# A change to a kernel

A Trainium2 kernel in raw Bass. Each change is traced through the code before it is run; then its result is given, and at the end why.

## The inputs

From the reference program:

~~~python
D_MODEL = 1024
BATCH = 1
SEQ = 256
DEPTH = 1
N_MEM = 256
EPS = 1e-6
MIX_WIDTH = D_MODEL
M_HEADS = 4
M_WIDTH = MIX_WIDTH // 2
M_DV = M_WIDTH // M_HEADS
M_DK = M_DV // 2
CONV_K = 4
CHUNK = 64
F_BIAS_LO = 3.0
F_BIAS_HI = 6.0
A_HEADS = 4
A_DV = 128
A_WIDTH = A_HEADS * A_DV
Q_LORA = 256
KV_LORA = 128
NOPE_DIM = 128
ROPE_DIM = 64
A_QK = NOPE_DIM + ROPE_DIM
ROPE_THETA = 10000.0
Q_BLOCK = 128
IN_SPLITS = (M_WIDTH, M_WIDTH, M_WIDTH, M_HEADS, M_HEADS, Q_LORA, KV_LORA, ROPE_DIM)
IN_COLS = sum(IN_SPLITS)
X_HEADS = 4
X_HD = 128
X_WIDTH = X_HEADS * X_HD
D_FF = 4 * D_MODEL
N_META = 16
ATT_HEADS = 8
ATT_KV_HEADS = 2
ATT_HEAD_DIM = 64
WINDOW = 128
WINDOW_CHUNKS = WINDOW // CHUNK
GLA_HEADS = 4
GLA_DK = 64
GLA_DV = 128
GLA_GATE_RANK = 16
GLA_GATE_TEMP = 16.0
D_FF_2 = 2816
ATT_Q = ATT_HEADS * ATT_HEAD_DIM
ATT_KV = ATT_KV_HEADS * ATT_HEAD_DIM
GLA_QK = GLA_HEADS * GLA_DK
GLA_V = GLA_HEADS * GLA_DV
_drawn_inputs = setup_inputs
def setup_inputs(seed=0):
    out = dict(first_inputs(seed))
    for name, value in second_inputs(seed + 1).items():
        if name != "x":
            out[name + "_2"] = value
    return out
def setup_inputs(seed=0):
    import zlib
    import numpy as np
    out = dict(_drawn_inputs(seed))
    spreads = {}
    factors = {'conv_b': 5.226,
     'b_igate': 64.0,
     'm_out_g': 7.969,
     'cq_norm_g': 5.137,
     'ckv_norm_g': 3.007,
     'qk_norm_q': 4.508,
     'qk_norm_k': 5.397,
     'a_out_g': 4.573,
     'norm_x_g': 8.0,
     'norm_mem_g': 8.0,
     'xq_norm_g': 8.0,
     'xk_norm_g': 8.0,
     'norm_ffn_g': 3.607,
     'ffn1_norm_2': 8.0,
     'mix_norm_2': 7.394,
     'gla_gate_b_2': 6.749,
     'gla_out_norm_2': 29.878,
     'att_sinks_2': 8.0,
     'ffn2_norm_2': 33.053}
    for name, (base, spread) in spreads.items():
        noise = np.random.default_rng([zlib.crc32(name.encode()), seed]).standard_normal(out[name].shape)
        drawn = base * np.exp(spread * noise) if base else spread * noise
        out[name] = __import__('jax').numpy.asarray(drawn.astype(out[name].dtype))
    for name, factor in factors.items():
        out[name] = (out[name] * factor).astype(out[name].dtype)
    return out
~~~

## The kernel

This version passes the check below. Parts that the changes do not touch are left out, as marked.

~~~python
from contextlib import ExitStack
import numpy as np
import concourse.bass as bass
from concourse import mybir
from concourse.alu_op_type import AluOpType as ALU
F32 = mybir.dt.float32
F32R = mybir.dt.float32r
I32 = mybir.dt.int32
ACT = mybir.ActivationFunctionType
AX = mybir.AxisListType.X
P = 128
D = 1024
EPS = 1e-6
T1 = 256
T2 = 272
NMETA = 16
# ... lines 17 to 20 left out
NRAW = 6
NHL = 4
SL = 4 * T2
# ... lines 24 to 44 left out
VEC = {}
# ... lines 46 to 52 left out
def constants():
# ... lines 54 to 67 left out
    for t in range(2):
# ... lines 69 to 76 left out
        d[:, o:o + len(keys)] = np.where(seen, dist, np.float32(1e33))
    put("dist", d)
    same = (r[:, None] // 64 == r[None, :] // 64) & (r[:, None] <= r[None, :])
    put("gmask", np.concatenate([same, same], 1).astype(np.float32))
    s = np.ones((1, T2), np.float32)
    s[0, 0] = 0
    s[0, 16::64] = 0
    put("scan", np.repeat(s, P, 0))
    inv = (np.float32(1.0) / (np.float32(10000.0) ** (np.arange(0, 64, 2, dtype=np.float32) / np.float32(64))))
    put("invf", np.concatenate([inv, inv, inv, inv]).astype(np.float32)[:, None])
    put("shift", np.repeat(np.float32([0, 0.25]), 64)[:, None])
    put("turn", np.repeat(np.float32([0, 0.25 * TWO_PI]), 64)[:, None])
    put("sign", np.concatenate([-np.ones(32), np.ones(32)]).astype(np.float32)[:, None])
    put("eps", np.full((P, 1), EPS, np.float32))
    put("one", np.ones((P, 1), np.float32))
    sel = np.zeros((4, 512), np.float32)
    for h in range(4):
        sel[h, 128 * h:128 * h + 128] = 1
    put("sel", sel)
# ... lines 96 to 112 stand in the diff
        self.count, self.value, self.known, self.sems = {}, {}, None, {}
    def up(self, name, *keys, by=1):
        n = self.count.get(name, 0) + by
        self.count[name] = n
        for key in keys:
            self.value[name, key] = n
        return self.sems.get(name), by
    def at(self, name, key):
        return self.sems.get(name), 1 if self.known is None else self.known[name, key]
# ... lines 122 to 127 left out
class Gemm:
    def __init__(self, K, groups, order=None, lead=0, plain=0):
        self.K, self.groups, self.lead, self.plain = K, groups, lead, plain
        self.numbers = list(range(K // P))
        self.by_place = order or self.numbers
    def width(self, g):
        return sum(c for _, _, _, c in self.groups[g][0])
    def units(self, g):
        per = min(self.K // P, SLOT // self.width(g))
        order = self.numbers if g < self.plain else self.by_place
        first = [[k] for k in order[:self.lead]]
        return first + [order[i:i + per] for i in range(self.lead, len(order), per)]
def columns(w, n, width=512, r0=0):
    per = width // P
    return [([(w, r0, width * g, width)], [(128 * j, 128, per * g + j) for j in range(per)])
            for g in range(n // width)]
# ... lines 144 to 148 left out
    return [([(w, 0, c, 512)], [(128 * j, 128, (n, j0 + j)) for j in range(4)]) for n, j0, c in named]
def same_place(n):
    pairs = [(8 * i + j, 8 * i + j + 4) for i in range((n + 7) // 8) for j in range(4) if 8 * i + j + 4 < n]
# ... lines 152 to 159 stand in the diff
    "memv": Gemm(D, [([("wkv_x", 0, 512, 512)], [(128 * j, 128, ("mv", j)) for j in range(4)])]),
    "uq": Gemm(256, [([("w_uq", 0, 384 * g, 384)],
                      [(192 * h, 128, ("qn", 2 * g + h)) for h in range(2)]
                      + [(192 * h + 128, 64, ("qr", 2 * g + h)) for h in range(2)]) for g in range(2)]),
    "ukv": Gemm(128, [([("w_ukv", 0, 0, 1024)], [(256 * h, 128, ("kn", h)) for h in range(4)])]),
    "w_out": Gemm(D, columns("w_out", D), OUT_ORDER),
    "wq_x": Gemm(D, columns("wq_x", 512)),
    "wo_x": Gemm(512, columns("wo_x", D)),
    "ff1a": Gemm(D, [([("w_ff1", 0, 512 * g, 512)], [(128 * j, 128, 4 * g + j) for j in range(4)])
                     for g in range(4)]),
    "ff1b": Gemm(D, [([("w_ff1", 0, 2048 + 512 * g, 512)], [(128 * j, 128, 4 * g + j) for j in range(4)])
                     for g in range(4)]),
    "ff2a": Gemm(2048, columns("w_ff2", D)),
    "ff2b": Gemm(2048, columns("w_ff2", D, r0=2048)),
    "sw1": Gemm(D, swiglu_columns("ffn1_w_gate_2", "ffn1_w_up_2"), same_place(8), plain=1),
    "dn1": Gemm(FF2, columns("ffn1_w_down_2", D), same_place(22)),
    "in2": Gemm(D, [([("w_in_2", 0, 2304, 16), ("w_in_2", 0, 768, 256)],
# ... lines 177 to 180 left out
    "gvr": Gemm(D, wide("w_in_2", (("gv", 0, 1280), ("gr", 0, 1792))), same_place(8), plain=1),
    "gab": Gemm(D, wide("w_in_2", (("ga", 0, 2320), ("ga", 4, 2832), ("gb", 0, 3344), ("gb", 4, 3856))), same_place(8)),
    "branch": Gemm(512, [([(n, 0, 512 * g, 512)], [(128 * j, 128, (kind, 4 * g + j)) for j in range(4)])
                         for g in range(2) for n, kind in (("w_branch_att_2", "a"), ("w_branch_gla_2", "b"))]),
    "out2": Gemm(D, columns("w_out_2", D)),
    "sw2": Gemm(D, swiglu_columns("ffn2_w_gate_2", "ffn2_w_up_2")),
# ... lines 187 to 192 stand in the diff
    "sw1": lambda tag: tag[1] if tag[0] == "u" else None, "sw2": lambda tag: tag[1] if tag[0] == "u" else None,
    "branch": lambda tag: tag[1] if tag[0] == "b" else None,
}
def first_columns(name, g, i):
    ks, width = GEMM[name].units(g)[i], GEMM[name].width(g)
    skew = {"sw1": 0, "dn1": 0, "in2": g == 2, "gvr": g, "gab": 1}.get(name)
    at, shift = [], 0
    for n, k in enumerate(ks):
        while skew is not None and (n * width // 16 + shift - k - skew) % 4:
            shift += 1
        at.append(n * width + 16 * shift)
# ... lines 204 to 206 left out
def split_blocks(parts, half, name, g, i):
    at, width = first_columns(name, g, i), GEMM[name].width(g)
    step = at[1] - at[0] if len(at) > 1 else width
    assert all(a == at[0] + n * step for n, a in enumerate(at)) and at[0] + len(at) * step <= PITCH
    return parts[:, half, at[0]:at[0] + len(at) * step].rearrange("p (k c) -> p k c", c=step)[:, :, 0:width]
def streamed_after(name, k):
    if name in ("small", "uv", "o"):
        return [("first_split", k)]
# ... lines 215 to 227 left out
class Plan:
    def __init__(self):
        self.steps, self.loads, self.did = [], [], set()
        self.unit, self.half, self.half_before, self.unit_last = {}, {}, {}, {}
# ... lines 232 to 258 left out
        self.unit[name, g, i] = v
# ... lines 260 to 263 left out
    def gemm(self, name, parts=None):
        gm, late = GEMM[name], None
        for g, (_, tiles) in enumerate(gm.groups):
            if parts is not None and g not in parts:
                continue
            units = gm.units(g)
            for i in range(len(units)):
                for k in units[i]:
# ... lines 272 to 276 left out
                for j, (_, _, tag) in enumerate(tiles):
                    if i == 0:
                        yield from self.until(banks=1)
                        self.take("gemm", name, tag)
                    self.step("tile", name, g, i, j)
# ... lines 282 to 288 stand in the diff
                        if name == "o":
                            yield from self.until(("mem_split", 7))
                        if name == "memk":
                            yield from self.until(("rope", "k"), ("latent_split", 2))
                        if name == "w_out":
                            yield from self.until(("evac", "o", 0, 3), ("rstd_sum", "mem"))
# ... lines 295 to 298 left out
                        self.step("evac", name, g, j)
# ... lines 300 to 309 left out
        for _ in range(n):
# ... lines 311 to 335 left out
    def rstd(self, tag, *after):
# ... lines 337 to 343 left out
    def norm(self, tag, after, scaled=True):
        n = 1 if tag == "kr" else 2
        if tag in ("kr", "qr"):
            yield from self.until(("zeroed", "squares"))
        for i in range(n):
            yield from self.until(*after(i))
            self.step("norm_square", tag, i)
            yield True
        for i in range(n):
            yield from self.until(banks=1)
            self.take("norm", tag, i)
            self.step("norm_sum", tag, i)
            yield True
        for i in range(n):
            self.step("norm_rs", tag, i)
            self.leave("norm", tag, i)
            yield True
            if scaled:
                self.step("scaled", tag, i)
                yield True
# ... lines 364 to 395 left out
    def first_block(self):
        self.weave({
# ... lines 398 to 405 left out
            "W": self.gemm("w_out"), "x": self.rstd("x", ("evac", "w_out", 1, 3)), "Q": self.gemm("wq_x"),
            "k": self.norm("kx", lambda i: [("evac", "memk", 0, 2 * i + 1), ("y_split", "mla", 3),
                                           ("y_split", "mlstm", 3)]),
            "l": self.norm("qx", lambda i: [("evac", "wq_x", 0, 2 * i + 1), ("y_split", "mla", 3)]),
# ... lines 410 to 420 left out
    def swiglu(self, i):
        sw = self.gemm(f"sw{i}")
        self.run(sw, 12)
        self.run(self.rstd(f"f{i}"))
        self.run(sw)
        self.run(self.gemm(f"dn{i}"))
# ... lines 427 to 432 stand in the diff
    def zeros(self):
        for name in ("gates", "squares", "key", "queries", "mlstm"):
            self.step("zeroed", name)
            yield True
    def first_squares(self):
        for k in range(8):
            yield from self.until(("first_split", k))
            self.step("first_square", k)
            yield True
        yield from self.rstd("mix")
# ... lines 443 to 448 left out
    def mem_splits(self):
# ... lines 450 to 454 left out
        yield from self.rstd("mem")
    def mem_values(self):
        for i in range(2):
            yield from self.single("mem_turned", i, after=[("evac", "memv", 0, 3), ("y_split", "mlstm", 3)],
                                   banks=1)
    def mla_latent(self):
        yield from self.until(("evac", "small", 0, 1), ("evac", "small", 0, 2), ("evac", "small", 0, 3))
        self.step("latent_square")
        yield True
        yield from self.until(banks=1)
# ... lines 465 to 469 left out
        yield True
        for i in range(3):
# ... lines 472 to 478 stand in the diff
    def mla_products(self):
        yield from self.gemm("uq")
# ... lines 481 to 483 left out
        for j in range(4):
# ... lines 485 to 487 left out
            self.step("evac", "ukv", 0, j)
# ... lines 489 to 509 left out
        before = [("scores", tag, h - 1)] * (h >= 1) + [("turn", tag, h - 2)] * (h >= 2)
# ... lines 511 to 564 left out
        yield from self.until(banks=1)
# ... lines 566 to 588 left out
        before = [("mlstm_scores", h - 1)] * (h >= 1) + [("mlstm_values", h - 2)] * (h >= 2)
# ... lines 590 to 602 left out
        yield from self.until(banks=2)
# ... lines 604 to 631 left out
        for _ in range(4):
# ... lines 633 to 673 left out
        before = [("window_scores", h - 1)] * (h >= 1) + [("window_turn", h - 2)] * (h >= 2)
# ... lines 675 to 706 left out
        for kind in ("ga", "gb"):
# ... lines 708 to 713 left out
def views(t):
    def S(i, a=0, b=SL, rows=P):
        return t["S"][0:rows, i * SL + a:i * SL + b]
    def cst(name, rows=P, a=0, b=None):
        o, w = CST[name]
        return t["cst"][0:rows, o + a:o + (w if b is None else b)]
    def vec(name, i=0, rows=P):
        o, _ = VEC[name]
        return t["vec"][0:rows, o + i:o + i + 1]
    return S, cst, vec
def norm_tiles(t, tag):
    S, _, _ = views(t)
# ... lines 726 to 740 left out
def attention_tiles(t, tag):
    S, _, _ = views(t)
# ... lines 743 to 751 left out
    at = SL * (k // 4) + n * (k % 4) if name in ("Y", "YL") else n * k
# ... lines 753 to 767 left out
def pe_program(e, t, plan, ev):
    at, up = ev.at, ev.up
    S, cst, vec = views(t)
    ident = cst("ident")
    GT = t["GT"]
# ... lines 773 to 867 left out
    def tile(name, g, i, j):
        gm = GEMM[name]
        units = gm.units(g)
        v, width = plan.unit[name, g, i], gm.width(g)
# ... lines 872 to 879 left out
        ps = bank(use) if i == 0 else t["ps"][plan.bank[use]]
        over, freed = i == len(units) - 1, j == len(gm.groups[g][1]) - 1
        for n, k in enumerate(units[i]):
# ... lines 883 to 892 left out
        keys = [("tile", name, tag)] * over + [("unit", v)] * freed
# ... lines 894 to 896 left out
            keys = [("tile", name, tag)]
        if keys:
# ... lines 899 to 905 stand in the diff
            e.wait_ge(*at("in_early", 0))
# ... lines 907 to 915 stand in the diff
            return
        e.wait_ge(*at("sum", (tag, 7)))
        e.matmul(pb, cst("ones"), t["ACC"][:, 0:n], start=True, stop=True).then_inc(*up("rstd_sum", tag))
    def norm_sum(tag, i):
        rows, sq = norm_tiles(t, tag)[3:5]
        a, z = norm_part(t, tag, i)
        pb = bank(("norm", tag, i))[:, 0:z - a]
        if rows < P:
            e.wait_ge(*at("in_cst", 0))
        e.wait_ge(*at("norm_square", (tag, i)))
        e.matmul(pb, cst("ones" if rows == P else "ones64"), sq[:, a:z], start=True, stop=True).then_inc(
# ... lines 927 to 933 left out
    def latent_values(i):
        v = plan.unit["ukv", 0, 0]
        half = plan.half[v]
        wh, wl = (rows4(t[n][:, a, 0:1024])[:, :, 128:256] for n, a in (("wh", half), ("wl", low_half(half))))
        ps = bank(("latent_values", i))
# ... lines 939 to 943 left out
    def scores(tag, h):
        pairs, _, _, n0, _ = attention_tiles(t, tag)
        ps = bank(("scores", tag, h))
        if tag == "mla":
            e.wait_ge(*at("scaled", ("qn", 1)))
            e.wait_ge(*at("scaled", ("kn", 1)))
            e.wait_ge(*at("rope", "q"))
            e.wait_ge(*at("rope", "k"))
        else:
            e.wait_ge(*at("scaled", ("qx", h // 2)))
            e.wait_ge(*at("scaled", ("kx", 1)))
# ... lines 955 to 959 left out
    def turn(tag, h):
        _, _, _, n0, blocks = attention_tiles(t, tag)
        pr = t["PR"][:, h % 2, 0:n0 + 256]
        ps = bank(("turn", tag, h))
# ... lines 964 to 967 left out
    def values(tag, h):
        _, V, _, _, _ = attention_tiles(t, tag)
        PT = t["PT"][:, h % 2]
        ps = bank(("values", tag, h))
# ... lines 972 to 983 left out
    def gate_sums():
# ... lines 985 to 987 left out
        e.matmul(pf, cst("ident", P, 4, 8), GT[:, 0, :], start=True, stop=True).then_inc(*up("gate_sums", 0))
# ... lines 989 to 1007 left out
        ps = bank(("mlstm_qk", h, 0))[:, 0:256]
# ... lines 1009 to 1020 left out
        ps = bank(("mlstm_scores", h, 1))
# ... lines 1022 to 1105 left out
        ps, o = bank(("window_scores", h)), T2 * (2 * (h // 4) + h % 2)
# ... lines 1107 to 1115 left out
        ps = bank(("window_turn", h, 0))
# ... lines 1117 to 1120 left out
        ps = bank(("window_turn", h, 1))
# ... lines 1122 to 1127 left out
        ps = bank(use) if h % 2 == 0 else t["ps"][plan.bank[use]]
# ... lines 1129 to 1149 left out
def unit_parts(t, plan, v):
    name, g, i = plan.loads[v]
    nk, width = len(GEMM[name].units(g)[i]), GEMM[name].width(g)
    raw = t["raw"][:, v % NRAW, 0:nk * width].rearrange("p (k c) -> p k c", k=nk)
    half = plan.half[v]
    return raw, split_blocks(t["wh"], half, name, g, i), split_blocks(t["wl"], low_half(half), name, g, i)
def act_program(e, t, plan, ev):
    at, up = ev.at, ev.up
    S, cst, vec = views(t)
    X, G, ACC, GT = t["X"], t["G"], t["ACC"], t["GT"]
    G4 = lambda i: GT[0:4, i, :]
    MEM = t["S"][:, 11 * SL:11 * SL + 2048]
# ... lines 1162 to 1168 left out
    def silu_tables():
        tables("silu_and_others")
    def split(v):
# ... lines 1172 to 1184 stand in the diff
                e.wait_ge(*at("rstd_sum", SUM_BEFORE[stage]))
            e.activation(ACC[:, 0:n], src, ACT.Square).then_inc(*up("square", (stage, k)))
        else:
            if k >= 3:
                e.wait_ge(*at("sum", (stage, k - 2)))
# ... lines 1190 to 1195 stand in the diff
            if k == k0:
                e.wait_ge(*at(f"in_x{i}", 0))
        e.activation(part(t, "U", k, T1), X[:, k, NMETA:T2], ACT.Identity,
                     scale=vec("gmix", k)).then_inc(*up("u_hi", ("mix", k)))
    def first_square(k):
        square("mix", k, X[:, k, NMETA:T2])
    def rstd(tag):
        exp_tables()
        n = T2 if tag in ("f1", "mix2") else T1
        out = (t["RM"] if tag == "mem" else t["RS"])[:, 0:n]
        pb = t["ps"][plan.bank["rstd", tag]][:, 0:n]
# ... lines 1207 to 1215 left out
        elif tag in ("mix2", "fin"):
            e.wait_ge(*at("evacuated", ({"mix2": "sw1", "fin": "sw2"}[tag], ("u", 21))))
        elif tag == "f2":
            e.wait_ge(*at("evacuated", ("gab", ("gb", 7))))
        e.activation(out, pb, ACT.Ln, scale=1.0 / D, bias=cst("eps")).then_inc(*up("rstd_ln", tag))
        e.wait_ge(*at("rstd_ln", tag))
        e.activation(out, out, ACT.Exp, scale=-0.5).then_inc(*up("rstd", tag))
# ... lines 1223 to 1227 left out
    def mem_split(k):
        src = MEM[:, 256 * k:256 * k + 256]
        e.wait_ge(*at("in_mem", 0))
        e.activation(part(t, "H", k, T1), src, ACT.Identity, scale=vec("gmem", k)).then_inc(*up("mem_hi", k))
        square("mem", k, src)
    def evac(name, g, j):
        gm = GEMM[name]
        tag = gm.groups[g][1][j][2]
        if name in ("uq", "ukv"):
# ... lines 1237 to 1239 left out
            dst = {"qn": S(2), "qr": S(3), "kn": S(4)}[kind][0:m, 256 * h:256 * h + 256]
            e.wait_ge(*at("gemm", ("tile", name, tag)))
            e.activation(dst, ps[0:m, 0:256], ACT.Copy).then_inc(*up("latent_copied", (name, tag)))
        elif name in ("w_out", "wo_x", "ff2b", "dn1", "out2", "dn2"):
# ... lines 1244 to 1249 left out
            if stage == "f1" and k == 0:
                e.wait_ge(*at("in_meta", 0))
# ... lines 1252 to 1272 left out
        elif name in ("sw1", "sw2"):
            kind, n = tag
            i, T = 2 + n % 4, T2 if name == "sw1" else T1
            e.wait_ge(*at("evacuated", (name, tag)))
            if kind == "g":
                silu_tables()
                e.activation(S(i, T2, T2 + T), S(i, 0, T), ACT.Silu).then_inc(*up("silu", (name, n)))
            else:
                if n == 0:
                    e.wait_ge(*at("gemm", ("end", "ff2b" if name == "sw1" else "out2")))
                e.activation(part(t, "H", n, T), S(i, 2 * T2, 2 * T2 + T), ACT.Copy).then_inc(*up("h_hi", (name, n)))
# ... lines 1284 to 1289 left out
    def norm_square(tag, i):
        src, _, _, rows, sq, _ = norm_tiles(t, tag)
        a, z = norm_part(t, tag, i)
        if tag == "kr":
            e.wait_ge(*at("evacuated", ("small", "kr")))
# ... lines 1295 to 1315 left out
        e.activation(sq[0:rows, a:z], src[:, a:z], ACT.Square).then_inc(*up("norm_square", (tag, i)))
    def norm_rs(tag, i):
        _, _, dim, rows, _, rs = norm_tiles(t, tag)
# ... lines 1319 to 1322 left out
        e.activation(rs[0:rows, a:z], pb, ACT.Ln, scale=1.0 / dim, bias=cst("eps", rows)).then_inc(
            *up("norm_ln", (tag, i)))
        e.wait_ge(*at("norm_ln", (tag, i)))
        e.activation(rs[0:rows, a:z], rs[0:rows, a:z], ACT.Exp, scale=-0.5).then_inc(*up("norm_rs", (tag, i)))
# ... lines 1327 to 1339 left out
    def latent_square():
        e.wait_ge(*at("evacuated", ("small", "ckv")))
# ... lines 1342 to 1355 left out
        ps = t["ps"][plan.bank["latent_values", i]]
        e.wait_ge(*at("gemm", ("latent_v", i)))
        e.activation(S(5, 512 * i, 512 * i + 512), ps[:, :], ACT.Copy).then_inc(*up("latent_v", i))
    def scores_exp(tag, h):
        _, _, _, n0, _ = attention_tiles(t, tag)
# ... lines 1361 to 1375 left out
    def turn_read(tag, h):
        _, _, _, n0, _ = attention_tiles(t, tag)
        ps = t["ps"][plan.bank["turn", tag, h]]
# ... lines 1379 to 1382 left out
    def values_read(tag, h):
        _, _, out, _, _ = attention_tiles(t, tag)
        ps = t["ps"][plan.bank["values", tag, h]]
# ... lines 1386 to 1414 left out
        ps = t["ps"][plan.bank["mlstm_qk", h, 0]]
# ... lines 1416 to 1508 left out
        ps = t["ps"][plan.bank["window_turn", h, 0]]
# ... lines 1510 to 1513 left out
        ps = t["ps"][plan.bank["window_turn", h, 1]]
        e.wait_ge(*at("window_turn", (h, 1)))
        e.activation(t["PTM"][0:16, c, 0:256], ps[0:16, 0:256], ACT.Copy).then_inc(*up("window_turned", (h, 1)))
    def branch_gates(kind, i):
        a = (5 if kind == "ga" else 7) * SL + 1024 * i
        g = t["S"][:, a:a + 1024]
# ... lines 1520 to 1527 stand in the diff
        "turn_read": turn_read, "values_read": values_read, "gate_logs": gate_logs,
        "gate_columns_read": gate_columns_read, "conv_silu": conv_silu, "v_turned_read": v_turned_read,
# ... lines 1530 to 1539 left out
def dve_program(e, t, plan, ev):
    at, up = ev.at, ev.up
    S, cst, vec = views(t)
    X, G, ACC, GT, RS = (t[n] for n in ("X", "G", "ACC", "GT", "RS"))
    G4 = lambda i: GT[0:4, i, :]
    MEM = t["S"][:, 11 * SL:11 * SL + 2048]
    def split(v):
        if v >= len(plan.loads):
            return
        raw, wh, wl = unit_parts(t, plan, v)
        e.wait_ge(*at("w_hi", v))
        e.tensor_tensor(wl, raw, wh.bitcast(F32), ALU.subtract).then_inc(*up("w_lo", v))
    def zeroed(what):
        if what == "start":
            e.memset(t["RM"][:, :], 0.0).then_inc(*up("zeroed", "warm"))
        elif what == "gates":
            e.memset(GT[:, :, :], 0.0).then_inc(*up("zeroed", "gates"))
        elif what == "squares":
            e.memset(t["SY3"][64:128, 0:1024], 0.0).then_inc(*up("zeroed", "squares"))
        elif what == "key":
            e.memset(t["S"][64:128, SL + 512:SL + 768], 0.0).then_inc(*up("zeroed", "key"))
        elif what == "queries":
            e.memset(t["S"][64:128, 3 * SL:3 * SL + 1024], 0.0).then_inc(*up("zeroed", "queries"))
# ... lines 1563 to 1573 left out
    def first_split(k):
        hi = part(t, "U", k, T1)
        e.wait_ge(*at("u_hi", ("mix", k)))
# ... lines 1577 to 1583 stand in the diff
        e.wait_ge(*at("square", (stage, k)))
        if k >= 2:
            e.wait_ge(*at("sum", (stage, k - 1)))
        e.tensor_tensor(acc, acc, G[:, k % 2, 0:n], ALU.add).then_inc(*up("sum", (stage, k)))
    def first_square(k):
# ... lines 1589 to 1628 left out
    def low_and_square(name, k):
        stage = SPLIT_INTO[name]
        if stage != "fin":
            n = T2 if stage in ("f1", "mix2") else T1
            if k == 0:
                e.wait_ge(*at("gemm", ("end", {"x": "o", "ffn": "wq_x", "f1": "ff1b", "mix2": "sw1",
                                               "f2": "gab"}[stage])))
                if stage == "f1":
                    e.wait_ge(*at("in_meta", 0))
            e.wait_ge(*at("evacuated", (name, k)))
            e.wait_ge(*at("u_hi", (stage, k)))
            e.scalar_tensor_tensor(part(t, "UL", k, n), X[:, k, T2 - n:T2], vec(GAIN[stage], k),
# ... lines 1641 to 1643 left out
    def evac(name, g, j):
        gm = GEMM[name]
        off, m, tag = gm.groups[g][1][j]
        done = (name, tag)
        if name in ("uq", "ukv"):
            return
# ... lines 1650 to 1658 stand in the diff
            dst = {"u": t["UR"][:, n, 3:259], "v": S(10, 256 * n, 256 * n + 256),
                   "o": S(11, 256 * n, 256 * n + 256)}[kind]
            e.wait_ge(*at("rstd", "mix"))
            if kind == "o":
                e.wait_ge(*at("square", ("mem", 7)))
                e.wait_ge(*at("mem_lo", 7))
            e.tensor_tensor(dst, ps[:, 0:T1], RS[:, 0:T1], ALU.mult).then_inc(*up("evacuated", done))
        elif name in ("memk", "memv"):
            kind, n = tag
            e.wait_ge(*at("rstd", "mem"))
# ... lines 1669 to 1672 left out
            dst = S(0 if kind == "mk" else 12, 256 * n, 256 * n + 256)
            e.tensor_tensor(dst, ps[:, 0:T1], t["RM"][:, 0:T1], ALU.mult).then_inc(*up("evacuated", done))
        elif name == "wq_x":
            if tag == 0:
                e.wait_ge(*at("rstd", "x"))
                e.wait_ge(*at("y_hi", ("mla", 3)))
            e.tensor_tensor(S(5, 256 * tag, 256 * tag + 256), ps[:, 0:T1], RS[:, 0:T1], ALU.mult).then_inc(
                *up("evacuated", done))
        elif name in ("ff1a", "ff1b"):
            if tag == 0 and name == "ff1a":
                e.wait_ge(*at("rstd", "ffn"))
# ... lines 1684 to 1690 left out
            e.scalar_tensor_tensor(S(i, 0, T1), ps[:, 0:T1], 0.0, RS[:, 0:T1], ALU.max, ALU.mult).then_inc(
                *up("evacuated", done))
        elif name in ("w_out", "wo_x", "ff2a", "ff2b", "dn1", "out2", "dn2"):
            T = T2 if name == "dn1" else T1
            xs = X[:, tag, T2 - T:T2]
            if name not in ("dn1", "out2", "dn2"):
                e.tensor_tensor(xs, ps[:, 0:T], xs, ALU.add).then_inc(*up("evacuated", done))
            else:
                e.scalar_tensor_tensor(xs, ps[:, 0:T], 0.5, xs, ALU.mult, ALU.add).then_inc(*up("evacuated", done))
# ... lines 1700 to 1705 left out
        elif name in ("sw1", "sw2"):
            kind, n = tag
            i, T = 2 + n % 4, T2 if name == "sw1" else T1
            g_, a = S(i, 0, T), S(i, 2 * T2, 2 * T2 + T)
            if kind == "g":
                if n == 0:
                    e.wait_ge(*at("rstd", "f" + name[2]))
# ... lines 1713 to 1718 left out
                e.tensor_tensor(g_, ps[:, 0:T], RS[:, 0:T], ALU.mult).then_inc(*up("evacuated", done))
            else:
                e.wait_ge(*at("silu", (name, n)))
                e.tensor_tensor(g_, S(i, T2, T2 + T), RS[:, 0:T], ALU.mult).then_inc(*up("silu_scaled", (name, n)))
                e.wait_ge(*at("silu_scaled", (name, n)))
                e.tensor_tensor(a, ps[:, 0:T], g_, ALU.mult).then_inc(*up("evacuated", done))
        elif name in ("in2", "gvr", "gab"):
            kind, n = tag
            if name == "in2" and tag == ("gl", 0):
                e.wait_ge(*at("rstd", "mix2"))
# ... lines 1729 to 1738 left out
            T = T1 if kind in NO_META else T2
            dst = {"aq": S(0), "gq": S(2), "gk": S(2, 2 * T2, 4 * T2), "gv": S(3), "gr": S(4),
                   "av": t["AVT"], "gl": G[0:16, 0, :], "ga": t["S"][:, 5 * SL:7 * SL],
                   "gb": t["S"][:, 7 * SL:9 * SL]}[kind][:, T * n:T * n + T]
            e.tensor_tensor(dst, ps[0:m, 0:T], RS[0:m, T2 - T:T2], ALU.mult).then_inc(*up("evacuated", done))
# ... lines 1744 to 1756 left out
                e.scalar_tensor_tensor(d, gate, 1.0, ps[:, 0:T1], ALU.add, ALU.mult).then_inc(*up("evacuated", done))
                return
            e.wait_ge(*at("gates_tanh", ("gb", n // 4)))
            e.scalar_tensor_tensor(d2, gate, 1.0, ps[:, 0:T1], ALU.add, ALU.mult).then_inc(*up("evacuated", done))
            e.wait_ge(*at("evacuated", done))
            e.tensor_tensor(d3, d, d2, ALU.add).then_inc(*up("branch_sum", n))
    def hidden_low(name, n):
        e.wait_ge(*at("h_hi", (name, n)))
        if name in ("ff1a", "ff1b"):
            full, T = S(2 + n % 4, T2, T2 + T1), T1
        elif name in ("sw1", "sw2"):
            T = T2 if name == "sw1" else T1
            full = S(2 + n % 4, 2 * T2, 2 * T2 + T)
        else:
            full, T = S(n % 4, 2 * T2, 2 * T2 + T1), T1
        e.tensor_tensor(part(t, "HLO", n, T), full, part(t, "H", n, T).bitcast(F32), ALU.subtract).then_inc(*up("h_lo", (name, n)))
    def scaled(tag, i):
        x, _, _, rows, _, rs = norm_tiles(t, tag)
# ... lines 1775 to 1777 left out
        e.scalar_tensor_tensor(x[:, a:z], x[:, a:z], gain, rs[0:rows, a:z], ALU.mult, ALU.mult).then_inc(
# ... lines 1779 to 1793 left out
    def rope(what):
        KR, T3, KRO, QR = S(0, 768, 1024, 64), t["SY3"], S(1, 512, 768, 64), S(3)
        if what == "k":
            e.wait_ge(*at("norm_rs", ("kr", 0)))
            e.scalar_tensor_tensor(KR, KR, vec("kr", 0, 64), t["PR"][0:64, 0, 0:256], ALU.mult, ALU.mult).then_inc(
                *up("scaled", ("kr", 0)))
            e.wait_ge(*at("scaled", ("kr", 0)))
# ... lines 1801 to 1810 left out
        e.wait_ge(*at("scaled", ("qr", 1)))
# ... lines 1812 to 1851 left out
    def scores_max(tag, h):
        _, _, _, n0, _ = attention_tiles(t, tag)
        wid, c = n0 + 256, h % 2
        ps = t["ps"][plan.bank["scores", tag, h]]
# ... lines 1856 to 1871 left out
    def probabilities(tag, h):
        _, _, _, n0, _ = attention_tiles(t, tag)
# ... lines 1874 to 1881 left out
    def gate_sums():
        e.wait_ge(*at("evacuated", ("small", "g")))
        e.tensor_scalar(GT[0:8, 0, :], GT[0:8, 0, :], vec("bg", 0, 8), None, ALU.add).then_inc(*up("gates", "biased"))
    def gate_sums_read():
        pf = t["ps"][plan.bank["gate_sums", 0]][0:4, 0:256]
        e.wait_ge(*at("gate_sums", 0))
        e.tensor_copy(GT[0:4, 1, :], pf).then_inc(*up("gates", "f"))
        e.wait_ge(*at("gates", "f"))
        e.scalar_tensor_tensor(G4(2), G4(1), -1.0, G4(1), ALU.mult, ALU.min).then_inc(*up("gates", "negative"))
    def gate_scans():
# ... lines 1892 to 1894 left out
        e.tensor_tensor_scan(G4(1), cst("ones", 4, 0, 1).to_broadcast([4, 256]), G4(5), 0.0, ALU.mult,
                             ALU.add).then_inc(*up("gates", "sum"))
        e.wait_ge(*at("gates", "sum"))
# ... lines 1898 to 1921 left out
        ps = t["ps"][plan.bank["mlstm_qk", h, 0]]
# ... lines 1923 to 1938 left out
        ps = t["ps"][plan.bank["mlstm_scores", h, 1]]
# ... lines 1940 to 1968 left out
            e.tensor_scalar(Z[:, T2 * i:T2 * i + T2], t["ps"][plan.bank["gla_logits", i]][:, 0:T2], vec("glab", i),
                            None, ALU.add).then_inc(*up("gla_z", i))
# ... lines 1971 to 2041 left out
        ps = t["ps"][plan.bank["window_scores", h]]
# ... lines 2043 to 2066 left out
    def store():
        e.wait_ge(*at("rstd", "fin"))
        e.wait_ge(*at("gained", 3))
        e.tensor_tensor(X[:, 0:4, NMETA:T2], rows4(S(8, 0, 1024)),
                        RS[:, 0:T1].rearrange("p (h c) -> p h c", h=1).to_broadcast([P, 4, T1]), ALU.mult).then_inc(
            *up("final", 3))
        for k in range(4, 8):
            e.scalar_tensor_tensor(X[:, k, NMETA:T2], X[:, k, NMETA:T2], vec("gfin", k), RS[:, 0:T1], ALU.mult,
                                   ALU.mult).then_inc(*up("final", k))
    stages = {
        "split": split, "zeroed": zeroed, "zeroed_again": zeroed_again, "first_split": first_split, "first_square": first_square, "angles": angles,
        "rotary_tables": rotary_tables, "mem_split": mem_split, "evac": evac, "hidden_low": hidden_low,
        "scaled": scaled, "latent_square": latent_square, "latent_split": latent_split, "rope": rope,
# ... lines 2080 to 2085 left out
        "gla_intra_read": gla_intra_read, "window_v_turned": window_v_turned, "window_biased": window_biased,
        "window_probabilities": window_probabilities, "store": store,
    }
# ... lines 2089 to 2094 stand in the diff
    def unit(v):
        name, g, i = plan.loads[v]
        gm, s = GEMM[name], v % NRAW
        ks, width = gm.units(g)[i], gm.width(g)
        nk, off = len(ks), 0
        if v >= NRAW:
            e.wait_ge(*at("w_lo", v - NRAW))
        parts = gm.groups[g][0]
        for n, (w, r0, c0, c) in enumerate(parts):
            apart = ks[1] - ks[0] if nk > 1 else 1
            src = t[w][r0:r0 + gm.K, c0:c0 + c].rearrange("(k p) c -> p k c", p=P)[:, ks[0]:ks[-1] + 1:apart, :]
            dst = t["raw"][:, s, 0:nk * width].rearrange("p (k c) -> p k c", k=nk)[:, :, off:off + c]
            e.dma_start(dst, src).then_inc(*up(f"raw{s}", *([v] if n == len(parts) - 1 else []), by=16))
# ... lines 2108 to 2127 stand in the diff
            e.wait_ge(*at("mlstm_log", (3, 1)))
            e.wait_ge(*at("scores_masked", 3))
            e.wait_ge(*at("mlstm_sums", 3))
            e.dma_start(cst[:, OVER:OVER + NLATE], t["d_cst"][:, NCST:NCST + NLATE]).then_inc(
                *up("in_late", 0, by=16))
# ... lines 2133 to 2144 stand in the diff
def build(nc, aps, out):
    with ExitStack() as ctx:
        def sb(name, shape, dt=F32):
            return ctx.enter_context(nc.sbuf_tensor(name, shape, dt))
# ... lines 2149 to 2161 left out
        t["X"] = sb("X", [P, 8, T2])
# ... lines 2163 to 2171 left out
        t["S"] = sb("S", [P, 13 * SL])
        t["raw"] = sb("raw", [P, NRAW, SLOT])
        t["RS"] = sb("RS", [P, T2])
# ... lines 2175 to 2201 left out
        at = nc.sbuf_base
# ... lines 2203 to 2206 left out
        t["ps"] = [ctx.enter_context(nc.psum_tensor(f"ps{i}", [P, 512], F32)) for i in range(8)]
        plan, ev = Plan(), Events()
        for program in (pe_program, act_program, dve_program, sp_program):
            program(Counting(), t, plan, ev)
        ev.known, ev.count = ev.value, {}
        ev.sems = {n: ctx.enter_context(nc.semaphore(f"s_{n}")) for n in sorted({n for n, _ in ev.known})}
        block = ctx.enter_context(nc.Block())
        @block.sync
        def _(e):
            sp_program(e, t, plan, ev)
        @block.tensor
        def _(e):
            pe_program(e, t, plan, ev)
        @block.scalar
        def _(e):
            act_program(e, t, plan, ev)
        @block.vector
        def _(e):
            dve_program(e, t, plan, ev)
def kernel(**inputs):
    import concourse.bacc as _bacc
    from concourse.bass_utils import run_bass_kernel_spmd as _run
    g = {k: np.asarray(v) for k, v in inputs.items()}
    vec = np.zeros((P, NVEC), np.float32)
# ... lines 2231 to 2236 stand in the diff
    put("gx", tiles(g["norm_x_g"]))
    put("gmem", tiles(g["norm_mem_g"]))
    put("gffn", tiles(g["norm_ffn_g"]))
# ... lines 2240 to 2245 left out
    put("convw", g["conv_w"][0].reshape(4, 4, P).transpose(2, 1, 0).reshape(P, 16))
# ... lines 2247 to 2252 left out
    put("kr", g["qk_norm_k"][0, 128:, None])
# ... lines 2254 to 2256 left out
    put("glao", tiles(g["gla_out_norm_2"]))
    put("bg", np.concatenate([g["b_igate"][0], g["b_fgate"][0]])[:, None])
# ... lines 2259 to 2266 stand in the diff
    arrays["d_glagw"] = np.concatenate([g["gla_gate_w_2"][0], np.zeros((P - 16, 256), np.float32)])
    for name in WEIGHTS:
        arrays[name] = np.ascontiguousarray(g[name][0])
# ... lines 2270 to 2276 stand in the diff
~~~

## The check

Each version is built for the chip and then run in the instruction-level simulator with its race detector on. The run must end, and the outputs must be finite and agree with the reference within bounds. A version can fail by a data race, a semaphore race, a deadlock, NaN or inf, wrong values, a read of memory that it has not written, or a refusal by the build. The simulator fills memory that was never written with NaN and refuses most reads of bytes that still belong to an earlier tile.

## Change 1, to the kernel above

~~~diff
--- before.py
+++ after.py
@@ -96,17 +96,10 @@
     return c
 OUT_ORDER = [4, 5, 6, 7, 0, 1, 2, 3]
 ORDER_1 = (
-    "zzzXzzsssXwYXYXYwXssXYsYswssssssYrXsssssssYXwYrYYrsssspfraMMMMsaffwffMwfffMffwfMMwfwffffbfwaafffapfw"
-    "fwfbfccbabcfcwcwcffpcfqwcMfdfeefoModqfwqqecceodowodoeodgdwdcocpeweocoqoqoodqqoecqqoqqqgqqqogqpwwpmm4"
-    "mg4emmmgmggwm5m454t5mgmmm54wm404w66401660m515m0w160065776012w701713n652732743n7567n2nnnnun7uuunn3ww2"
-    "1uu23uu123un2hu33huhhhnuhhhhhnnwnnWWwWWWWWwkWWWkWwWwkkkWWWWWWWWWWWWWWWkWQwwQwkWWWWwQQQQQQQQwQNxxQQQk"
-    "QQwlwlllllllAABNBABNABANCBADCABDCCDBABCDCABDCDOODwOOCCDDOOOOOOOOOwwwOOO"
+    ""
 )
 ORDER_2 = (
-    "vvvvwvvviiiviiwiiviwviiivvgaivvvviiiiiaiiiiiiiaiVwiwViVigVgiiiaiigiggigaiiigggaiiiiwiVwgwgVgaxa0garg"
-    "r0rrwrkkgrwrr0rkkrrwrArrg0qqAr00r1wppggw1qggqgqgq21gpxg2ggwp1qggw2ggppgpggw1q3gpB30wgw2ggg1gw3gg3ggt"
-    "gwtgggB24wwA1CA4gt3B2D53C5B2CD4534CDg46D5351o6o7465gggogogggg7gowo64g77woog5g6oo7gg67bo567ow7ooobbbb"
-    "bwbbbbwwbbwbbbbbbbbbbbbwbwwbbtbwbbbb"
+    ""
 )
 class Events:
     def __init__(self):
@@ -152,8 +145,8 @@
     order = [k for pair in pairs for k in pair]
     return order + [k for k in range(n) if k not in order]
 GEMM = {
-    "small": Gemm(D, [([("w_in", 0, 1536, 456)], [(0, 8, "g"), (8, 128, "cq0"), (136, 128, "cq1"), (264, 128, "ckv"),
-                                                  (392, 64, "kr")])], lead=2),
+    "small": Gemm(D, [([("d_small", 0, 0, 456)], [(384, 72, "kr"), (0, 128, "cq0"), (128, 128, "cq1"),
+                                                  (256, 128, "ckv")])], lead=2),
     "uv": Gemm(D, wide("w_in", (("u", 0, 0), ("v", 0, 512)))),
     "o": Gemm(D, wide("w_in", (("o", 0, 1024),))),
     "memk": Gemm(D, [([("wkv_x", 0, 0, 512)], [(128 * j, 128, ("mk", j)) for j in range(4)])]),
@@ -187,6 +180,7 @@
     "dn2": Gemm(FF2, columns("ffn2_w_down_2", D)),
 }
 FIRST = [(0, 1), (1, 1), (2, 2), (4, 2), (6, 2)]
+ON_ACT = 2
 NO_META = ("gq", "aq", "gr", "ga", "gb")
 HIDDEN = {
     "ff1a": lambda tag: tag, "ff1b": lambda tag: tag,
@@ -282,7 +276,7 @@
                     if j == len(tiles) - 1:
                         self.halves.append((self.half[v], v))
                     if i == len(units) - 1:
-                        if tag == "g":
+                        if tag == "kr":
                             yield from self.until(("zeroed", "gates"))
                         if name in RSTD:
                             yield from self.until(("rstd", RSTD[name]))
@@ -427,6 +421,7 @@
     def first_splits(self):
         self.step("zeroed", "start")
         self.step("warm")
+        yield True
         for k in range(8):
             self.step("first_split", k)
             yield True
@@ -472,7 +467,7 @@
             self.step("latent_split", i)
             yield True
     def key_rope(self):
-        yield from self.norm("kr", lambda i: [("evac", "small", 0, 4)], scaled=False)
+        yield from self.norm("kr", lambda i: [("evac", "small", 0, 0)], scaled=False)
         yield from self.until(("rotary_tables",))
         self.step("rope", "k")
         yield True
@@ -899,7 +894,7 @@
             mm.then_inc(*up("gemm", *keys))
     def warm():
         e.wait_ge(*at("zeroed", "warm"))
-        for _ in range(7):
+        for _ in range(6):
             e.matmul(t["ps"][7][:, 0:256], t["RM"][:, 0:128], t["RM"][:, 0:256], start=True, stop=True)
     def rstd_sum(tag):
         if tag == "mix":
@@ -907,9 +902,9 @@
         n = T2 if tag in ("f1", "mix2") else T1
         pb = bank(("rstd", tag))[:, 0:n]
         if tag == "fin":
-            e.wait_ge(*at("sum", (tag, 3)))
+            e.wait_ge(*at("sum", (tag, 4)))
             e.matmul(pb, cst("ones"), t["ACC"][:, 0:n], start=True, stop=False)
-            for k in range(4, 8):
+            for k in range(5, 8):
                 e.wait_ge(*at("square", (tag, k)))
                 mm = e.matmul(pb, cst("ones"), S(7, 256 * k - 1024, 256 * k - 768), start=False, stop=(k == 7))
             mm.then_inc(*up("rstd_sum", tag))
@@ -1172,13 +1167,13 @@
         if v >= len(plan.loads):
             return
         raw, wh, _ = unit_parts(t, plan, v)
-        e.wait_ge(*at(f"raw{v % NRAW}", v))
+        e.wait_ge(*at(f"first_raw{v}" if v < len(FIRST) else f"raw{v % NRAW}", v))
         if plan.half_before[v] is not None:
             e.wait_ge(*at("gemm", ("unit", plan.half_before[v])))
         e.activation(wh, raw, ACT.Copy).then_inc(*up("w_hi", v))
     def square(stage, k, src):
         n = src.shape[-1]
-        if stage == "fin" and k >= 4:
+        if stage == "fin" and k >= 5:
             e.activation(S(7, 256 * k - 1024, 256 * k - 768), src, ACT.Square).then_inc(*up("square", (stage, k)))
         elif k == 0:
             if stage in SUM_BEFORE:
@@ -1190,6 +1185,8 @@
             e.activation(G[:, k % 2, 0:n], src, ACT.Square).then_inc(*up("square", (stage, k)))
     def first_split(k):
         if k == 0:
+            for v in range(ON_ACT):
+                first_weights(e, t, plan, ev, v)
             silu_tables()
             e.wait_ge(*at("in_vec", 0))
         for i, (k0, _) in enumerate(FIRST):
@@ -1520,8 +1517,12 @@
         silu_tables()
         e.wait_ge(*at("evacuated", ("gab", (kind, 4 * i + 3))))
         e.activation(g, g, ACT.Tanh, scale=0.5).then_inc(*up("gates_tanh", (kind, i)))
+    def store():
+        for k in (5, 7):
+            e.wait_ge(*at("final", k))
+            e.dma_start(t["out"][:, k, :], X[:, k, NMETA:T2]).then_inc(*up("stored_act", k, by=16))
     stages = {
-        "split": split, "first_split": first_split, "first_square": first_square, "rstd": rstd,
+        "split": split, "first_split": first_split, "first_square": first_square, "rstd": rstd, "store": store,
         "rotary_tables": rotary_tables, "mem_split": mem_split, "evac": evac, "norm_square": norm_square,
         "norm_rs": norm_rs, "y_split": y_split, "latent_square": latent_square, "latent_rs": latent_rs,
         "latent_split": latent_split, "latent_values_read": latent_values_read, "scores_exp": scores_exp,
@@ -1577,7 +1578,7 @@
         e.scalar_tensor_tensor(part(t, "UL", k, T1), X[:, k, NMETA:T2], vec("gmix", k), hi.bitcast(F32), ALU.mult,
                                ALU.subtract).then_inc(*up("u_lo", ("mix", k)))
     def add_square(stage, k):
-        if k == 0 or stage == "fin" and k >= 4:
+        if k == 0 or stage == "fin" and k >= 5:
             return
         n = T2 if stage in ("f1", "mix2") else T1
         acc = ACC[:, 0:n]
@@ -1650,9 +1651,12 @@
         ps = t["ps"][plan.bank["gemm", name, tag]]
         e.wait_ge(*at("gemm", ("tile", name, tag)))
         if name == "small":
-            dst = {"g": GT[0:8, 0, :], "cq0": S(0, 0, 256), "cq1": S(0, 256, 512), "ckv": S(0, 512, 768),
-                   "kr": S(0, 768, 1024, 64)}[tag]
+            dst = {"cq0": S(0, 0, 256), "cq1": S(0, 256, 512), "ckv": S(0, 512, 768), "kr": S(0, 768, 1024, 64)}[tag]
             e.wait_ge(*at("rstd", "mix"))
+            if tag == "kr":
+                m = 64
+                e.tensor_tensor(GT[0:8, 0, :], ps[64:72, 0:T1], RS[64:72, 0:T1], ALU.mult).then_inc(
+                    *up("evacuated", ("small", "g")))
             e.tensor_tensor(dst, ps[0:m, 0:T1], RS[0:m, 0:T1], ALU.mult).then_inc(*up("evacuated", done))
         elif name in ("uv", "o"):
             kind, n = tag
@@ -2089,6 +2093,11 @@
     for name, *args in plan.steps:
         if name in stages:
             stages[name](*args)
+def first_weights(e, t, plan, ev, v):
+    name, g, i = plan.loads[v]
+    ks, width = GEMM[name].units(g)[i], GEMM[name].width(g)
+    dst = t["raw"][:, v, 0:len(ks) * width].rearrange("p (k c) -> p k c", c=width)
+    e.dma_start(dst, t["d_small"][:, ks[0]:ks[-1] + 1, :]).then_inc(*ev.up(f"first_raw{v}", v, by=16))
 def sp_program(e, t, plan, ev):
     at, up = ev.at, ev.up
     X, cst, wqk = t["X"], t["cst"], t["wqk"]
@@ -2108,20 +2117,16 @@
             off += c
     e.dma_start(t["vec"][:, :], t["d_vec"]).then_inc(*up("in_vec", 0, by=16))
     for i, (k, n) in enumerate(FIRST):
-        e.dma_start(X[:, k:k + n, NMETA:T2],
-                    t["d_x"][128 * k:128 * k + 128 * n, :].rearrange("(k p) s -> p k s", p=P)).then_inc(
-            *up(f"in_x{i}", 0, by=16))
-        if i < 4:
-            unit(i)
+        e.dma_start(X[:, k:k + n, NMETA:T2], t["d_x"][:, k:k + n, :]).then_inc(*up(f"in_x{i}", 0, by=16))
+        if i >= ON_ACT:
+            first_weights(e, t, plan, ev, i)
     e.dma_start(cst[:, 0:EARLY], t["d_cst"][:, 0:EARLY]).then_inc(*up("in_early", 0, by=16))
     e.dma_start(t["S"][:, SL + 768:SL + 1024].bitcast(I32), t["d_pos"].partition_broadcast(128)).then_inc(*up("in_pos", 0, by=16))
-    unit(4)
     unit(5)
     e.dma_start(cst[:, EARLY:NCST], t["d_cst"][:, EARLY:NCST]).then_inc(*up("in_cst", 0, by=16))
-    e.dma_start(t["S"][:, 11 * SL:11 * SL + 2048].rearrange("p (k s) -> p k s", k=8),
-                t["d_mem"].rearrange("(k p) s -> p k s", p=P)).then_inc(*up("in_mem", 0, by=16))
+    e.dma_start(t["S"][:, 11 * SL:11 * SL + 2048], t["d_mem"]).then_inc(*up("in_mem", 0, by=16))
     e.dma_start(wqk[:, :, :], t["d_wqk"].rearrange("d (h e) -> d h e", h=4)).then_inc(*up("in_wqk", 0, by=16))
-    e.dma_start(X[:, :, 0:NMETA], t["d_meta"].rearrange("(k p) s -> p k s", p=P)).then_inc(*up("in_meta", 0, by=16))
+    e.dma_start(X[:, :, 0:NMETA], t["d_meta"]).then_inc(*up("in_meta", 0, by=16))
     for v in range(6, len(plan.loads)):
         unit(v)
         if plan.loads[v] == ("ff1b", 0, 0):
@@ -2133,12 +2138,12 @@
             e.wait_ge(*at("mlstm_qk", 3))
             e.dma_start(t["glagw"][:, :], t["d_glagw"]).then_inc(*up("in_gg", 0, by=16))
     e.wait_ge(*at("final", 3))
-    e.dma_start(t["out"][0:512, :].rearrange("(k p) s -> p k s", p=P), X[:, 0:4, NMETA:T2]).then_inc(
-        *up("stored", 3, by=16))
-    for k in range(4, 8):
+    e.dma_start(t["out"][:, 0:4, :], X[:, 0:4, NMETA:T2]).then_inc(*up("stored", 3, by=16))
+    for k in (4, 6):
         e.wait_ge(*at("final", k))
-        e.dma_start(t["out"][128 * k:128 * k + 128, :], X[:, k, NMETA:T2]).then_inc(*up("stored", k, by=16))
-    e.wait_ge(*at("stored", 7))
+        e.dma_start(t["out"][:, k, :], X[:, k, NMETA:T2]).then_inc(*up("stored", k, by=16))
+    e.wait_ge(*at("stored", 6))
+    e.wait_ge(*at("stored_act", 7))
 WEIGHTS = ["w_in", "w_uq", "w_ukv", "w_out", "wq_x", "wkv_x", "wo_x", "w_ff1", "w_ff2", "ffn1_w_gate_2",
            "ffn1_w_up_2", "ffn1_w_down_2", "w_in_2", "w_branch_att_2", "w_branch_gla_2", "w_out_2",
            "ffn2_w_gate_2", "ffn2_w_up_2", "ffn2_w_down_2"]
@@ -2231,6 +2236,8 @@
     def put(name, a):
         o, _ = VEC[name]
         vec[:a.shape[0], o:o + a.shape[1]] = a
+    def rows(a):
+        return np.ascontiguousarray(a.reshape(8, P, -1).transpose(1, 0, 2))
     def tiles(a):
         return a.reshape(-1, P).T
     put("gmix", tiles(g["norm_mix_g"]))
@@ -2259,8 +2266,8 @@
     put("sink", np.repeat(g["att_sinks_2"], P, 0))
     arrays = {
         "d_cst": constants(), "d_vec": vec,
-        "d_x": np.ascontiguousarray(g["x"][0].T), "d_mem": np.ascontiguousarray(g["mem"][0].T),
-        "d_meta": np.ascontiguousarray(g["meta_tokens_2"].T), "d_pos": np.ascontiguousarray(g["positions"][0]),
+        "d_x": rows(g["x"][0].T), "d_mem": rows(g["mem"][0].T).reshape(P, 2048), "d_meta": rows(g["meta_tokens_2"].T),
+        "d_small": rows(np.concatenate([g["w_in"][0][:, 1544:1992], g["w_in"][0][:, 1536:1544]], 1)), "d_pos": np.ascontiguousarray(g["positions"][0]),
     }
     arrays["d_wqk"] = np.ascontiguousarray(
         np.concatenate([g["wq_m"][0], g["wk_m"][0]], -1).transpose(1, 0, 2).reshape(P, 512))
@@ -2270,7 +2277,7 @@
     nc = _bacc.Bacc("TRN2", target_bir_lowering=False, num_devices=1, dynamic_dma_scratch_size=1024)
     aps = {n: nc.dram_tensor(n, a.shape, mybir.dt.from_np(a.dtype), kind="ExternalInput").ap()
            for n, a in arrays.items()}
-    out = nc.dram_tensor("out_t", (D, T1), F32, kind="ExternalOutput").ap()
+    out = nc.dram_tensor("out_t", (P, 8, T1), F32, kind="ExternalOutput").ap()
     build(nc, aps, out)
     r = _run(nc, [arrays], core_ids=[0])
-    return np.ascontiguousarray(r.results[0]["out_t"].T)[None]
+    return np.ascontiguousarray(r.results[0]["out_t"].transpose(2, 1, 0).reshape(T1, D))[None]
~~~

### Trace

1. The diff in order.
- ORDER_1 and ORDER_2 become empty strings.
- GEMM "small" reads `d_small`, with tiles kr (72 wide), cq0, cq1, ckv.
- `ON_ACT = 2` is added, and the plan's gates condition moves from "g" to "kr".
- `first_splits` gains a yield after warm, `key_rope` waits on evac index 0, and warm drops to 6 matmuls.
- The "fin" sum keeps k=4 in ACC.
- ACT split waits on `first_raw{v}`. ACT issues weight DMAs 0 and 1 and stores 5 and 7.
- DVE evacuates gates out of ps rows 64 to 71.
- SP loads and stores use partition-major DRAM layouts, and the host arrays and result are permuted to match.

2. Column layout of `d_small`. The host concatenates columns 1544:1992 (448) and 1536:1544 (8), 456 in all. In `w_in` the old tiles were g at 0, cq0 at 8, cq1 at 136, ckv at 264, kr at 392. Subtracting 8 gives cq0 0, cq1 128, ckv 256, kr 384 to 447, gates 448 to 455. Tile `(384, 72, "kr")` therefore yields 64 kr rows, then 8 gate rows at 64 to 71. Agrees.

3. Evacuation of kr. `m = 64`, then `e.tensor_tensor(GT[0:8, 0, :], ps[64:72, 0:T1], RS[64:72, 0:T1], ALU.mult)`. One input is PSUM and one is SBUF, both starting at partition 64. The output is SBUF from partition 0, with 8 partitions. Only one tensor comes from PSUM, as the Trainium skill's PSUM page requires of a VectorE instruction. RS has P rows. The second instruction reads ps[0:64] and increments `done` = ("small","kr"), later than the "g" increment on the same DVE queue. A wait for kr therefore also covers the gates read of the bank.

4. Is key "g" still produced for its reader? `gate_sums` on DVE waits `at("evacuated", ("small", "g"))`, and the new line records exactly that key. Plan indices: kr is 0, cq0 1, cq1 2, ckv 3. `mla_latent` waits on 1, 2, 3, which are still cq0, cq1 and ckv. `key_rope` now waits on 0. Any hidden gates wait on index 0 would still name the tile that holds the gates. The memset of GT is placed first by `if tag == "kr": ... ("zeroed", "gates")`. Closed.

5. First weight units. With `lead=2` and width 456, FIRST pairs (0,1),(1,1),(2,2),(4,2),(6,2) match units [0],[1],[2,3],[4,5],[6,7], so v runs 0 to 4. For v=2, dst is `raw[:, 2, 0:912]` viewed [128,2,456], and src is `d_small[:, 2:4, :]`, the same shape. ACT issues v=0 and 1; SP issues 2, 3, 4 for i>=2; unit(5) follows. Each has its own semaphore, reaching 16. The wait `f"first_raw{v}" if v < len(FIRST)` names the same one. For v=6 the name is raw0, counted from zero, so its first value is 16, and SP waits `w_lo` 0 before overwriting slot 0. That closes reuse of the slot, since w_lo 0 follows w_hi 0, which follows first_raw0.

6. Can ACT wait for a DMA that it has yet to issue? `split(0)` waits first_raw0, which ACT itself issues in `first_split(0)`. If a "split" step 0 stood before "first_split" 0 in plan.steps, ACT would stop for ever. The lines that emit "split" steps are left out. What prints is `streamed_after("small", k)` returning `("first_split", k)`, so the tile work of the first GEMM follows first_split. The printed code places zeroed, warm and a yield ahead of first_split(0). Whether another generator can emit split(0) at that new yield is not printed. It stays open as the one hang risk.

7. The empty orders. The weaver that reads ORDER_1 and ORDER_2 is left out. Printed generators guard their steps with `until(...)`, and semaphore values are computed from the plan by the Counting pass, so another interleaving gets matching values. Whether an empty string means a default pick cannot be read here. The added yield changes the old string's step count in any case, which fits a deliberate fallback. No printed line fails on it.

8. The "fin" sum. Square k=4 now takes the ACC branch: it writes G[:, 0], after waiting sum(fin,2) because k>=3. That wait guards G[:, 0] last used by k=2. DVE `add_square` for k=4 waits square 4 and sum 3, then adds. PE waits `sum (fin, 4)`, reads ACC with start=True, then adds k=5,6,7 at S(7) columns 256, 512, 768. ACT writes with the same formula, `256 * k - 1024`, from k>=5. All eight squares count once; stop falls at k=7. Closed.

9. Output stores. DVE increments `final` for 3, 4, 5, 6, 7, giving values 1 to 5. ACT waits 3 and 5, then sends X[:,5] and X[:,7] on `stored_act`, reaching 32. SP sends 0:4, 4 and 6 on `stored`, reaching 48. The Trainium skill's DMA page warns that two DMAs sharing a semaphore make an intermediate value unreliable. SP waits only the totals, 48 and 32, so every increment is needed. The ranges of `out[:, k, :]` are disjoint. ACT's "store" entry uses the plan step that DVE already uses.

10. Layouts. `rows` maps [1024, n] to [128, 8, n], with row 128k+p at [p, k]. x gives [128,8,256] for `d_x[:, k:k+n, :]` against X[:, k:k+n, 16:272], matching. mem reshapes to [128,2048], k-major, as MEM[:, 256k:] reads it. meta gives [128,8,16] against X[:, :, 0:16]. The result [128,8,256] transposed (2,1,0) is [256,8,128], reshaped to [256,1024], column 128k+p. Correct.

11. Warm matmuls. They write ps[7] after zeroed "warm"; six instead of seven changes no reader. The added yield leaves zeroed and warm together ahead of it. A matmul from another generator follows on the same engine, and the Trainium skill states that MATMULs complete in program order.

12. Weighing. Values, layouts, semaphores and the partition-64 evacuation all close on printed lines. The riskiest new access is ACT's split(0) reading raw slot 0, filled by ACT's own DMA. The printed line nearest to closing it is the `("first_split", k)` gate on the first GEMM. The emptied orders rest on an unseen weaver. A hang is the leading alternative, but no printed line reaches one, so a pass is the forecast.

Verdict before the run: it passes the check (chance of passing: 68 in 100).

### Result

The version passed the check.

## Why change 1 passed

A near version deadlocked:

~~~text
DeadlockException: Deadlock detected!
simulate(): machine quiescent with 14 timeline(s) still parked — deadlock:
  Core 0: ACT waits for SP, SP waits for DVE, DVE waits for ACT.
  Core 0: ACT is stuck at I-9563 (Activation, kernel.py:1173): s_raw0 (Sem196) is 16 and must be >= 1056. SP I-88 (DMACopy, kernel.py:2116) would add 16, but SP is stuck at it; 64 more instructions would add to it.
  Core 0: SP is stuck at I-88 (DMACopy, kernel.py:2116): s_w_lo (Sem231) is 0 and must be >= 1. DVE I-11554 (TensorTensor, kernel.py:15
~~~

From that version to this one:

~~~diff
--- before.py
+++ after.py
@@ -1168,5 +1168,5 @@
             return
         raw, wh, _ = unit_parts(t, plan, v)
-        e.wait_ge(*at(f"raw{v % NRAW}", v))
+        e.wait_ge(*at(f"first_raw{v}" if v < len(FIRST) else f"raw{v % NRAW}", v))
         if plan.half_before[v] is not None:
             e.wait_ge(*at("gemm", ("unit", plan.half_before[v])))
@@ -2098,5 +2098,5 @@
     ks, width = GEMM[name].units(g)[i], GEMM[name].width(g)
     dst = t["raw"][:, v, 0:len(ks) * width].rearrange("p (k c) -> p k c", c=width)
-    e.dma_start(dst, t["d_small"][:, ks[0]:ks[-1] + 1, :]).then_inc(*ev.up(f"raw{v}", v, by=16))
+    e.dma_start(dst, t["d_small"][:, ks[0]:ks[-1] + 1, :]).then_inc(*ev.up(f"first_raw{v}", v, by=16))
 def sp_program(e, t, plan, ev):
     at, up = ev.at, ev.up
~~~

The easiest place to break is the semaphore of the first weight DMAs, now issued by ACT for units 0 and 1 and by SP for 2 to 4. `ev.known, ev.count = ev.value, {}` makes `known` the same dictionary that `up` writes in the build pass. Counting runs pe, act, dve, sp; the build runs sync, tensor, scalar, vector. A name raised from SP and another engine is therefore recounted in another order, and its waits no longer match the order in which the increments are made. That rule comes from the code.

The near version raised `raw{v}` in `first_weights`, the names SP uses in `unit`. The build numbered SP's 65 DMAs on `raw0` first, so ACT's own became the 66th: 66 × 16 = 1056. The message agrees: `raw0` stands at 16, ACT needs 1056, SP's stuck DMA would add 16, and 64 more follow. SP waits `w_lo` 0, DVE's subtraction waits `w_hi` 0, and ACT waits `raw0`: a cycle.

Here `up(f"first_raw{v}", v, by=16)` and the matching wait give each of the five units a name with one DMA from one engine, so both passes give 16. `raw0` then belongs to SP alone. `stored` and `stored_act` are likewise split by engine.

On a chip. No chip run of this version is shown, and a pass in the simulator leaves that open.

The trace in hindsight. The forecast was right. Step 5 decided it, with "Each has its own semaphore" and the matching wait, but it never asked why `raw0` could not be shared.

Step 7 is too broad, since it holds only for a name that one engine raises, as here: "semaphore values are computed from the plan by the Counting pass, so another interleaving gets matching values". `up` rewrites the same dictionary in the build pass, and the near run shows 1056 where counting, with ACT before SP, gives 16.

Step 6 is too narrow in calling the early `split(0)` "the one hang risk": the near run hung on a shared name, which this version avoids. Its own doubt rested on left-out lines, as did the empty orders in step 7; the pass settles both for this build. Step 12 then weighed that gate and the emptied orders, and not the names.

To carry over. When a DMA moves to another engine's queue and keeps a semaphore name that a different engine also raises, compare the order in which the counting pass and the build pass run the engine programs, and check whether `up` can rewrite the values that `at` reads.
